# A change to a kernel

A Trainium2 kernel in raw Bass. Each change is traced through the code before it is run; then its result is given, and at the end why.

## The inputs

From the reference program:

~~~python
D_MODEL = 2048
BATCH = 1
SEQ = 256
DEPTH = 1
HEAD_DIM = 128
N_HEADS_DIFF = 6
N_HEADS_MOBA = 4
N_HEADS_DIL = 6
N_SELF_HEADS = N_HEADS_DIFF + N_HEADS_MOBA + N_HEADS_DIL
W_DIFF = N_HEADS_DIFF * HEAD_DIM
W_MOBA = N_HEADS_MOBA * HEAD_DIM
W_DIL = N_HEADS_DIL * HEAD_DIM
MIX_WIDTH = W_DIFF + W_MOBA + W_DIL
DIFF_QK_DIM = HEAD_DIM // 2
Q_BLOCK = 128
MOBA_BLOCK = 256
MOBA_TOPK = 3
MOBA_Q_CHUNK = 64
DIL_PAIRS = ((128, 1), (512, 4), (2048, 16))
DIL_BLOCK = 128
N_BUCKETS = 32
REL_MAX_DIST = 2048
N_MEM = 256
N_MEM_HEADS = 4
MEM_WIDTH = N_MEM_HEADS * HEAD_DIM
D_FF = 5632
CONV_WIDTH = 3
NORM_EPS = 1e-6
NEG_INF = -1e30
MIX_WIDTH_2 = D_MODEL
NSA_HEADS = 8
NSA_KV_HEADS = 2
HEAD_DIM_2 = MIX_WIDTH_2 // 2 // NSA_HEADS
NSA_WIDTH = NSA_HEADS * HEAD_DIM_2
GQA_GROUP = NSA_HEADS // NSA_KV_HEADS
KV_WIDTH = NSA_KV_HEADS * HEAD_DIM_2
ROPE_DIM = HEAD_DIM_2 // 4
ROPE_THETA = 500000.0
CMP_LEN = 32
CMP_STRIDE = 16
CMP_HIDDEN = 2 * HEAD_DIM_2
SEL_LEN = 64
def setup_inputs(seed=0):
    out = dict(first_inputs(seed))
    for name, value in second_inputs(seed + 1).items():
        if name != "x":
            out[name + "_2"] = value
    return out
def setup_inputs(seed=0):
    import zlib
    import numpy as np
    out = dict(_drawn_inputs(seed))
    spreads = {}
    factors = {'g_mix': 2.874,
     'diff_subln': 4.049,
     'g_cross': 8.0,
     'g_mem': 8.0,
     'g_ffn': 3.803,
     'conv_b': 8.0,
     'ff1_pre_g_2': 4.503,
     'ff1_post_g_2': 6.37,
     'mix_pre_g_2': 3.498,
     'mix_post_g_2': 13.6,
     'cmp_pos_k_2': 8.0,
     'nsa_gate_b_2': 50.085,
     'conv_b_2': 3.144,
     'rg_b_a_2': 54.164,
     'rg_b_i_2': 40.398,
     'attn_out_g_2': 27.918,
     'rec_out_g_2': 27.885,
     'ff2_pre_g_2': 22.925,
     'ff2_post_g_2': 37.391,
     'ple_pre_g_2': 34.612,
     'ple_post_g_2': 25.516,
     'cmp_pos_v_2': 6.571}
    for name, (base, spread) in spreads.items():
        noise = np.random.default_rng([zlib.crc32(name.encode()), seed]).standard_normal(out[name].shape)
        drawn = base * np.exp(spread * noise) if base else spread * noise
        out[name] = __import__('jax').numpy.asarray(drawn.astype(out[name].dtype))
    for name, factor in factors.items():
        out[name] = (out[name] * factor).astype(out[name].dtype)
    return out
~~~

## The kernel

This version passes the check below. Parts that the changes do not touch are left out, as marked.

~~~python
import math
from contextlib import ExitStack
import numpy as np
import concourse.bass as bass
from concourse import mybir
F32 = mybir.dt.float32
F32R = mybir.dt.float32r
I32 = mybir.dt.int32
ALU = mybir.AluOpType
ACT = mybir.ActivationFunctionType
AX_X = mybir.AxisListType.X
P = 128
# ... lines 13 to 19 left out
LEAD = 4
# ... lines 21 to 38 left out
PHASES = [("w_in", 5, 8), ("w_in_b", 7, 8), ("w_out", 4, 8), ("w_ck", 1, 8), ("w_cq", 1, 8), ("w_cv", 1, 8), ("w_co", 4, 2),
# ... lines 40 to 42 left out
PH = {}
_u = _c = 0
for _name, _cbs, _upc in PHASES:
    PH[_name] = dict(name=_name, u0=_u, c0=_c, cbs=_cbs, upc=_upc)
    _u += 84 if _name == "nsa" else _cbs * _upc
    _c += _cbs
# ... lines 49 to 55 stand in the diff
LAG = [3 if h < 6 else 2 for h in HEADS]
OUT_AT = [h if h < 6 else ([42, 43, 6, 7][h - 6] if h < 10 else 36 + h - 10) for h in range(16)]
def place_of(step, after):
# ... lines 59 to 62 left out
def stage_units():
    late = [("w", e, 512 * cb, u) for e, cb in ((1, 3), (2, 4), (3, 1)) for u in range(8)]
    cmp = [("c", c, u) for c in (1, 0) for u in range(8)]
    rec = [("w", 5 + j, 2584 + 512 * j, (u + 4 * (j == 3)) % 8) for j in range(4) for u in range(8)]
    units = [("w", 0, 0, u) for u in range(8)]
# ... lines 68 to 81 stand in the diff
RG_BANKS = [2, 3, 7, 2, 3, 7, 2, 3]
XC_LO = [8, 9, 10, 11, 14, 15, 18, 19]
OUT_GROUPS = [(0, 4), (4, 8), (8, 12), (12, 14), (14, 16)]
# ... lines 85 to 115 left out
class Chain:
# ... lines 117 to 121 left out
    def wait(self):
        self.eng.wait_ge(self.sem, self.n + self.reg)
    def __call__(self, ins):
        self.tick(ins)
        self.wait()
    def enter(self, i, per):
        self.first, self.per, self.reg = self.n, per, i * per
# ... lines 129 to 131 left out
def run_blocks(eng, ph, block, chain=None, per=0, peel=0):
# ... lines 133 to 147 left out
def program(nc, a, out):
    with ExitStack() as ctx:
# ... lines 150 to 166 left out
        OPR = sb("OPR", "op", [P, DC, 2, T], F32R)
        OPF = sb("OPF", "op", [P, 8192])
        HR = sb("HR", "h", [P, FC, 2, T], F32R)
        HF = sb("HF", "h", [P, FC * 512])
# ... lines 171 to 174 left out
        S = sb("S", "s", [P, 2688])
# ... lines 176 to 179 left out
        SM = sb("SM", "sm", [P, 64])
        acc = ctx.enter_context(nc.psum_tensor("acc", [P, 8, 512], F32))
# ... lines 182 to 185 left out
        hi_done, lo_done, units_used = sem("hi_done"), sem("lo_done"), sem("units_used")
        t1_full, acc_free = sem("t1_full"), sem("acc_free")
        xs_hi, xs_lo = sem("xs_hi"), sem("xs_lo")
# ... lines 189 to 191 left out
        tab_loaded, lam_loaded, mem_loaded = sem("tab_loaded"), sem("lam_loaded"), sem("mem_loaded")
# ... lines 193 to 195 left out
        var_ready, rstd_ready = sem("var_ready"), sem("rstd_ready")
# ... lines 197 to 200 left out
        rt_ps, rt_sb, rt_out, bias_loaded = sem("rt_ps"), sem("rt_sb"), sem("rt_out"), sem("bias_loaded")
# ... lines 202 to 226 left out
        r_sig, r_h, y_done = sem("r_sig"), sem("r_h"), sem("y_done")
# ... lines 228 to 259 left out
        NORMS = ["mix", "mem", "cross", "ffn", "final", "ff1_pre", "ff1_post", "mix_pre",
                 "attn", "rec", "mix_post", "ff2_pre", "ff2_post", "ple_pre", "ple_post"]
        N = {n: i for i, n in enumerate(NORMS)}
# ... lines 263 to 272 left out
        XS = {}
# ... lines 274 to 341 left out
        def _(sp):
# ... lines 343 to 392 left out
            for s, unit in enumerate(STAGE):
# ... lines 394 to 399 left out
                elif unit[0] == "g":
# ... lines 401 to 416 left out
            for n, (first, last) in enumerate(OUT_GROUPS):
                sp.wait_ge(out_done, n + 1)
                sp.dma_start(out.rearrange("(c p) t -> p c t", p=P)[:, first:last, :], X[:, first:last, :])\
# ... lines 420 to 422 left out
        def _(pe):
            def stat(name, src, bank=7, wait=True):
                pe.wait_ge(colsum_ready, N[name] + 1)
                pe.wait_ge(ones_set, 3)
                pe.matmul(acc[:, bank, 0:T], ones[:, :], src, start=True, stop=True).then_inc(stat_ready, 1)
                if wait:
                    pe.wait_ge(var_ready, N[name] + 1)
            colsum = S[:, 1024:1280]
# ... lines 431 to 434 left out
            def post_stat(name):
                pe.wait_ge(colsum_ready, N[name] + 1)
                pe.wait_ge(acc_free, last_of(PH[UNDER[name]]))
                pe.matmul(acc[:, post_bank(name), 0:T], ones[:, :], colsum, start=True, stop=False)
# ... lines 439 to 448 left out
                pe.wait_ge(var_ready, N[name] + 1)
            def late_stat(norm, ph):
                pe.wait_ge(acc_free, ph["c0"] + (2 if ph["name"] in PAIRED else 0 if ph["name"] == "ple_gb" else 1))
                pe.wait_ge(colsum_ready, N[norm] + 1)
                pe.wait_ge(ones_set, 3)
                pe.matmul(acc[:, stat_bank(ph), 0:T], ones[:, :], colsum, start=True, stop=True).then_inc(stat_ready, 1)
            def gemm(name, opr, ready, tiles=4, norm=None, after=None, cross=False, half=None):
# ... lines 456 to 458 left out
                late = 0 if name == "ple_gb" else 2 if name in PAIRED else 1
                def block(c, i):
                    paired = name in PAIRED and isinstance(i, int) and c == 0
                    if name in PAIRED and isinstance(i, int) and c == 1:
                        return
# ... lines 464 to 478 stand in the diff
                        for k in range(chunks):
                            if half is not None and v == 0 and paired:
                                pe.wait_ge(xs_lo, half + k + 1)
                            x = opr(chunks * u + k)
                            last = u == ph["upc"] - 1 and k == chunks - 1
                            first = u == 0 and k == 0
                            for t in range(tiles):
# ... lines 486 to 489 left out
                                mm = pe.matmul(acc[:, b + t, 0:T], wl[:, s, col:col + P], x[:, 0, :],
                                               start=False, stop=last and t % 2 == 0)
                                if t % 2 == 1 and not first:
# ... lines 493 to 502 stand in the diff
                    if after:
                        after(c)
# ... lines 505 to 512 stand in the diff
                s = n % SLOTS
                pe.wait_ge(lo_done, n + 1)
                for k in range(2):
                    for t in range(4):
# ... lines 517 to 521 left out
                        mm = pe.matmul(dst, w_lo, ks[k][:, 0, :], start=False, stop=last and k == 1,
                                       skip_group_check=True)
                mm.then_inc(units_used, 1)
# ... lines 525 to 554 left out
            def values(p):
                pe.wait_ge(a_pt, p + 1)
                pe.wait_ge(v_nat, p + 1)
                if p >= 7:
                    pe.wait_ge(xs_lo, XS["attn1"] + 3 + p - 6)
                elif p >= 1:
# ... lines 561 to 580 left out
            for s in range(56):
                g, u = PH["w_in_b"]["c0"] + s // 8, s % 8
                if u == 0:
                    pe.wait_ge(acc_free, g - 1)
                unit(PH["w_in_b"]["u0"] + s, g, [OPR[:, 2 * u + k, :, :] for k in range(2)], u == 0, u == 7)
# ... lines 586 to 599 stand in the diff
            Pm = [S[:, 512 * h:512 * (h + 1)] for h in range(4)]
            PTm = [HF[:, 8192 + 512 * h:8192 + 512 * (h + 1)] for h in range(4)]
            def v_unit(n, u):
# ... lines 603 to 612 left out
                mm.then_inc(units_used, 1)
# ... lines 614 to 631 left out
            def m_values(h):
                pe.wait_ge(m_pt, h + 1)
                if h >= 2:
                    pe.wait_ge(xs_lo, XS["catt"] + h - 1)
# ... lines 636 to 640 left out
            for u in range(8):
                v_unit(PH["w_cv"]["u0"] + u, u)
                if u == 0:
                    pe.wait_ge(rstd_ready, N["mem"] + 1)
# ... lines 645 to 647 left out
                if u - 3 in M_SCORES:
                    m_turn(M_SCORES.index(u - 3))
                if u in M_SCORES:
                    m_scores(M_SCORES.index(u))
# ... lines 652 to 656 left out
            gemm("w_co", lambda k: OPR[:, 4 + k, :, :], lambda u: pe.wait_ge(xs_lo, XS["catt"] + 2 * (u + 1)))
            def from_hidden(f):
                return (lambda k: HR[:, k, :, :]), (lambda u: pe.wait_ge(hid_lo, 11 * f + u // 2 + 1))
            gemm("up", *from_op(XS["ffn"]), half=XS["ffn"], norm="ffn")
            gemm("down", *from_hidden(0))
            post_stat("final")
            gemm("ff1_up", *from_op(XS["ff1"]), half=XS["ff1"], norm="ff1_pre")
# ... lines 664 to 666 left out
            n0, g0 = PH["nsa"]["u0"], PH["nsa"]["c0"]
# ... lines 668 to 671 left out
            def gate_unit(n, g, u):
                s = n % SLOTS
                pe.wait_ge(lo_done, n + 1)
                for k in range(8):
                    x, first, last = OPR[:, 8 * u + k, :, :], u == 0 and k == 0, u == 1 and k == 7
# ... lines 677 to 680 left out
                mm.then_inc(units_used, 1)
            def cmp_unit(n, c, u):
# ... lines 683 to 694 left out
                mm.then_inc(units_used, 1)
            def gate_pairs(n, r):
# ... lines 697 to 699 left out
                for j in range(4):
# ... lines 701 to 704 left out
                    if q >= 3:
                        pe.wait_ge(r_sig, q - 2)
# ... lines 707 to 715 left out
                mm.then_inc(units_used, 1)
# ... lines 717 to 809 left out
            for s, item in enumerate(STAGE):
                n = n0 + s
                if item[0] == "w":
                    _, e, _, u = item
                    first, last = u == (4 if e == 8 else 0), u == (3 if e == 8 else 7)
                    if first:
                        pe.wait_ge(acc_free, g0 + e - 1)
                    unit(n, g0 + e, [OPR[:, 2 * u + k, :, :] for k in range(2)], first, last)
                elif item[0] == "c":
                    cmp_unit(n, item[1], item[2])
                elif item[0] == "g":
# ... lines 821 to 827 left out
                if s == 2:
                    pe.wait_ge(var_ready, N["mix_pre"] + 1)
                rope(s)
                if s in (25, 38):
                    turn_values((25, 38).index(s))
# ... lines 833 to 840 left out
                if s - 4 in NSTART:
                    n_values(NSTART.index(s - 4))
                if s - 3 in NSTART:
                    n_turn(NSTART.index(s - 3))
                if s in NSTART:
                    n_scores(NSTART.index(s))
            for n in range(16):
                c, u = n // 4, n % 4
                if u == 0:
                    pe.wait_ge(acc_free, PH["wo_a"]["c0"] + c - 1)
                pe.wait_ge(xs_lo, XS["nsa"] + 2 * u + 2)
                unit(PH["wo_a"]["u0"] + n, PH["wo_a"]["c0"] + c, [OPR[:, 8 + 2 * u + k, :, :] for k in range(2)],
                     u == 0, u == 3)
                if n == 2:
                    stat("attn", colsum, wait=False)
            for n in range(16):
# ... lines 857 to 859 left out
                pe.wait_ge(xs_lo, XS["nsa"] + 8 + 2 * u + 2)
                unit(PH["wo_r"]["u0"] + n, PH["wo_r"]["c0"] + c, [OPR[:, 2 * u + k, :, :] for k in range(2)],
                     u == 0, u == 3)
                if n == 2:
                    pe.wait_ge(var_ready, N["attn"] + 1)
                    stat("rec", colsum, wait=False)
            pe.wait_ge(var_ready, N["rec"] + 1)
            post_stat("mix_post")
            gemm("ff2_up", *from_op(XS["ff2"]), half=XS["ff2"], norm="ff2_pre")
            gemm("ff2_down", *from_hidden(2))
            post_stat("ff2_post")
            from_p = (lambda k: HR[:, 8 + k, :, :]), (lambda u: pe.wait_ge(xs_lo, XS["p"] + 1))
            gemm("ple_gate", *from_op(XS["ple"]), half=XS["ple"])
            gemm("ple_p", *from_p)
            gemm("ple_gb", *from_op(XS["ple"]), norm="ple_pre")
# ... lines 875 to 877 left out
        def _(act):
            act.dma_start(vec[:, :], a["vec"]).then_inc(vec_loaded, 16)
            act.dma_start(SM[0:24, 56:57], a["gate_b"]).then_inc(gb_loaded, 16)
            act.dma_start(ident[:, :], a["cst"][:, 0:P]).then_inc(cst_loaded, 16)
            act.dma_start(HF[0:32, 0:16], a["table"]).then_inc(tab_loaded, 16)
            act.dma_start(HF[0:32, 512:1024], a["onehot"]).then_inc(tab_loaded, 16)
            act.dma_start(HF[0:16, 1024:1536], a["diag"]).then_inc(tab_loaded, 16)
            act.dma_start(T2[:, 0, :], a["lam"].rearrange("a n -> (a n)").partition_broadcast(P))\
               .then_inc(lam_loaded, 16)
            def split(u, i, upc=0):
                s = u % SLOTS
                act.wait_ge(raw_full[s], i * (2 * upc * 16 // SLOTS) + 16 * (u // SLOTS + 1))
                if u >= SLOTS:
                    act.wait_ge(units_used, i * (2 * upc) + (u - SLOTS + 1))
                act.activation(wh[:, s, :], raw[:, s, :], ACT.Copy).then_inc(hi_done, 1)
            def splits(ph, c, i, first=0, end=None):
                for u in range(first, ph["upc"] if end is None else end):
                    n = ph["u0"] + c * ph["upc"] + u + LEAD
                    if n < UNITS:
                        split(n, i, ph["upc"])
            def take(ph, c, i, tiles=4, used=None):
                g = ph["c0"] + c
                if used is None:
                    act.wait_ge(units_used, i * (2 * ph["upc"]) + (ph["u0"] + (c + 1) * ph["upc"]))
                else:
                    act.wait_ge(units_used, used)
# ... lines 904 to 919 left out
            def take_halves(ph, name):
                g = last_of(ph)
                b = bank_of(g)
                act.wait_ge(units_used, ph["u0"] + ph["cbs"] * ph["upc"])
# ... lines 924 to 926 left out
            def post_squares(name):
                src, done, count = last_quarter(name)
                act.wait_ge(colsum_ready, N[name] + 1)
# ... lines 930 to 959 left out
            def std(name, width=D, bank=7, factor=1.0):
                act.wait_ge(stat_ready, N[name] + 1)
                act.wait_ge(ones_set, 3)
                act.activation(S[:, 2304:2304 + T], acc[:, bank, 0:T], ACT.Sqrt, scale=1.0 / (width * factor * factor),
                               bias=SM[:, 60:61] if factor == 1.0 else SM[:, 61:62]).then_inc(var_ready, 1)
            def prep(src, gain, dst, norm=None, ph=None, sq=None, start=0):
                paired = ph and ph["name"] in PAIRED
# ... lines 967 to 1002 left out
            act.activation(SM[:, LAMS + 2:LAMS + 4], SM[:, LAMS:LAMS + 2], ACT.Exp).then_inc(lam_exp, 1)
# ... lines 1004 to 1010 left out
            gemm("w_in", bias_tiles, norm="mix")
# ... lines 1012 to 1023 left out
            def exps(m):
# ... lines 1025 to 1030 left out
                act.activation(P_sb[m % 2][:, 256:384], S_sb[m % 2][:, 256:384], ACT.Exp,
                               bias=SM[:, NMX + i + 1:NMX + i + 2],
                               accum_out=SM[:, SUM + i + 1:SUM + i + 2]).then_inc(a_p, 1)
# ... lines 1034 to 1074 left out
            for s in range(STEPS):
                split(PH["w_in_b"]["u0"] + s + LEAD, 0)
                attention(s)
                if s == 58:
                    act.wait_ge(a_o, 12)
                    act.dma_start(HF[:, MEMF:MEMF + 4096].rearrange("p (c t) -> p c t", t=T),
                                  a["mem"].rearrange("(c p) t -> p c t", p=P)).then_inc(mem_loaded, 16)
# ... lines 1082 to 1086 left out
                if s == 81:
                    std("mem")
            act.wait_ge(units_used, PH["w_ck"]["u0"])
            prep(lambda c: X[:, c, :], "g_cross", lambda c: HR[:, c, 0, :], "cross", PH["w_ck"], "cross")
            take(PH["w_ck"], 0, 0)
            splits(PH["w_cq"], 0, 0, 0, 4)
            std("cross", bank=(bank_of(PH["w_cq"]["c0"]) + 4) % 8 + 3)
            splits(PH["w_cq"], 0, 0, 4)
# ... lines 1095 to 1097 left out
            def m_exp(h):
                act.wait_ge(m_mx, h + 1)
                i = 2 * (h % 4)
                act.activation(Pm[h][:, 0:T], acc[:, h % 2, 0:T], ACT.Exp, scale=SCALE,
                               bias=SM[:, NMX + i:NMX + i + 1], accum_out=SM[:, SUM + i:SUM + i + 1])
                act.activation(Pm[h][:, T:2 * T], acc[:, h % 2, T:2 * T], ACT.Exp, scale=SCALE,
# ... lines 1104 to 1110 stand in the diff
                    h = M_SCORES.index(u - 3)
                    act.wait_ge(m_tp, h + 1)
                    act.activation(PTm[h], acc[:, 2 + h % 2, :], ACT.Copy).then_inc(m_pt, 1)
            act.wait_ge(units_used, PH["w_co"]["u0"])
            act.wait_ge(m_col, 1)
            act.activation(HF[:, MV + 512:MV + 1024], acc[:, 5, :], ACT.Copy, scale=SM[:, 59:60]).then_inc(m_vnat, 1)
# ... lines 1117 to 1130 stand in the diff
            SIL = S[:, 1024:2048].rearrange("p (c t) -> p c t", t=T)
            def ff_up(name, f, conv, norm):
                ph = PH[name]
# ... lines 1134 to 1155 left out
                def pair(j, i):
                    n = 11 * f + j + 1
                    splits(ph, 2 * j, i, 3 if j == 1 else 0)
                    take(ph, 2 * j, i)
                    if conv:
                        splits(ph, 2 * j + 1, i, 0, 1)
                    silu(j, i, G, n, lambda: splits(ph, 2 * j + 1, i, 1, 3))
                    splits(ph, 2 * j + 1, i, 3 if conv else 0)
# ... lines 1164 to 1181 left out
            split(PH["nsa"]["u0"] + LEAD, 0)
            std("mix_pre", bank=stat_bank(PH["in_c"]))
            n0, g0 = PH["nsa"]["u0"], PH["nsa"]["c0"]
            ptt = HF[:, NPT:NPT + 768].rearrange("p (b n) -> p b n", b=2)
            SEG = [(384, 399), (399, 414), (0, P), (P, 3 * P), (416, 416 + P), (416 + P, 416 + 3 * P)]
            def n_exp(h):
# ... lines 1188 to 1190 left out
                for i, (lo, hi) in enumerate(SEG):
                    e = act.activation(nsa_e[h % 2][:, lo:hi], nsa_s[h % 2][:, lo:hi], ACT.Exp,
                                       bias=SM[:, 8 * (h % 2) + i:8 * (h % 2) + i + 1],
                                       accum_out=SM[:, NSUM[h % 2] + i:NSUM[h % 2] + i + 1])
# ... lines 1195 to 1205 left out
            def gate_sigmoids(r, pairs):
                for j in pairs:
                    q = 4 * r + j
# ... lines 1209 to 1215 stand in the diff
                                           bias=v("rg_b_i_2" if r else "rg_b_a_2", h))
                    e.then_inc(r_sig, 1)
            def attn_hi(c):
                act.wait_ge(n_of, c + 1)
# ... lines 1220 to 1227 stand in the diff
                    act.wait_ge(proj_out, 8)
                    for j, w in enumerate((a["cmp_k_w2_2"], a["cmp_v_w2_2"])):
                        act.dma_start(W2[j].rearrange("p (j n) -> p j n", j=2),
# ... lines 1231 to 1236 left out
                if s == 3:
                    act.wait_ge(sp_e, 1)
                    act.activation(SM[:, SPC[1]:SPC[1] + 8], SM[:, SPC[0]:SPC[0] + 8], ACT.Exp, scale=-1.0)\
# ... lines 1240 to 1242 left out
                if s in (26, 46):
                    c = 1 if s == 26 else 0
                    act.wait_ge(units_used, n0 + s + 1)
                    act.activation(CHID[c], acc[0:30, 4 + c, 0:T], ACT.Gelu_apprx_tanh).then_inc(c_gelu, 1)
                if s == 49:
                    act.wait_ge(gb_loaded, 16)
                    act.wait_ge(acc_free, g0 + 5)
                    act.activation(HFc[0:24, ZG, :], HFc[0:24, ZG, :], ACT.Sigmoid,
                                   bias=SM[0:24, 56:57]).then_inc(gt_sig, 1)
                if s - 4 in NSTART:
                    n_out(NSTART.index(s - 4))
                if s - 3 in NSTART:
                    n_copy(NSTART.index(s - 3))
                if s in NSTART:
                    n_exp(NSTART.index(s))
# ... lines 1258 to 1261 left out
                                       scale=v("conv_w_2", 24 + k), bias=v("conv_b_2", k)).then_inc(r_c0, 1)
                if s - 1 in TAPS:
                    k = TAPS[s - 1]
# ... lines 1265 to 1272 stand in the diff
                    attn_hi(2 * (s - 80) + 1)
            def rec_hi(c):
                act.activation(OPR[:, c, 0, :], XC[:, c, :], ACT.Copy, scale=v("rec_out_g_2", c)).then_inc(xs_hi, 1)
            ph = PH["wo_a"]
            for n in range(16):
                split(ph["u0"] + n + LEAD, 0)
                if n == 2:
                    act.wait_ge(r_la, 1)
                    act.wait_ge(units_used, n0 + 84)
# ... lines 1282 to 1300 left out
            for n in range(16):
                if n < 15:
                    split(ph["u0"] + n + LEAD, 0)
                if n == 2:
                    std("rec", 1024)
# ... lines 1306 to 1317 left out
            def sigmoid(c):
                act.wait_ge(pg_pre, c + 1)
                act.activation(HFc[:, 4 * c:4 * c + 4, :], HFc[:, 4 * c:4 * c + 4, :], ACT.Sigmoid).then_inc(pg_sig, 1)
# ... lines 1321 to 1327 left out
            for c in range(3):
                splits(gp, c, 0)
                take(gp, c, 0)
            splits(gb, 0, 0, 0, 1)
            std("ple_pre", bank=stat_bank(gb))
            splits(gb, 0, 0, 1, 2)
            sigmoid(0)
            splits(gb, 0, 0, 2, 3)
# ... lines 1336 to 1353 left out
        def _(dve):
# ... lines 1355 to 1357 left out
            def split(u, i, upc=0):
                s = u % SLOTS
                dve.wait_ge(hi_done, i * (2 * upc) + (u + 1))
                dve.tensor_tensor(wl[:, s, :], raw[:, s, :], wh[:, s, :].bitcast(F32), ALU.subtract)\
                   .then_inc(lo_done, 1)
            def splits(ph, c, i, first=0, end=None):
                for u in range(first, ph["upc"] if end is None else end):
                    n = ph["u0"] + c * ph["upc"] + u + LEAD
                    if n < UNITS:
                        split(n, i, ph["upc"])
# ... lines 1368 to 1387 left out
            def gemm(name, evac, norm=None, post=None):
                ph = PH[name]
                def block(c, i):
# ... lines 1391 to 1395 left out
                    else:
                        if post and c == 3:
                            last = ph["upc"] - 1
# ... lines 1399 to 1402 left out
                        else:
                            late = 2 if name in PAIRED else 1
# ... lines 1405 to 1473 left out
            def rstd(name, dst=RSTD):
                n = N[name]
                dve.wait_ge(var_ready, n + 1)
# ... lines 1477 to 1487 left out
            def prep(first, src, gain, dst, ph=None, update=None, sq=None, start=0):
                paired = ph and ph["name"] in PAIRED
                for c in range(start, DC):
# ... lines 1491 to 1500 left out
                    dve.scalar_tensor_tensor(dst[:, c, 1, :], src(c), v(gain, c), dst[:, c, 0, :].bitcast(F32),
                                             ALU.mult, ALU.subtract).then_inc(xs_lo, 1)
# ... lines 1503 to 1519 left out
            def post_norm(y, first, gain, done, before=0):
                def update(g, one=None):
# ... lines 1522 to 1533 left out
                    chain.wait()
# ... lines 1535 to 1537 left out
            dve.memset(SM[:, 60:61], EPS).then_inc(ones_set, 1)
            dve.memset(SM[:, 61:62], 4.0 * EPS).then_inc(ones_set, 1)
            dve.memset(ones[:, :], 1.0).then_inc(ones_set, 1)
            dve.wait_ge(vec_loaded, 16)
            for u in range(DC // 2):
                if u % 2 == 0:
                    dve.wait_ge(x_in[u // 2], 16)
                for c in (2 * u, 2 * u + 1):
                    dve.wait_ge(xs_hi, XS["mix"] + c + 1)
                    dve.scalar_tensor_tensor(OPR[:, c, 1, :], X[:, c, :], v("g_mix", c), OPR[:, c, 0, :].bitcast(F32),
                                             ALU.mult, ALU.subtract).then_inc(xs_lo, 1)
                split(u, 0)
            dve.wait_ge(rt_ps, 1)
            dve.wait_ge(tab_loaded, 48)
# ... lines 1552 to 1561 left out
            dve.tensor_reduce(SM[:, LAMS:LAMS + 2], prod, AX_X, ALU.add).then_inc(lam_sum, 1)
# ... lines 1563 to 1568 left out
            def add_bias(m):
# ... lines 1570 to 1578 left out
                dve.tensor_reduce(SM[:, i + 1:i + 2], s[:, 256:384], AX_X, ALU.max, negate=True)\
# ... lines 1580 to 1585 left out
            def normalize(p):
                if p >= 1:
                    dve.wait_ge(a_tp, p)
                for n, m in enumerate(maps_of[p]):
                    dve.wait_ge(a_p, m + 1)
                    i = 2 * (m % 4)
                    r = SM[:, RZ + i:RZ + i + 2]
                    chain(dve.reciprocal(r, SM[:, SUM + i:SUM + i + 2]))
# ... lines 1594 to 1599 left out
                    else:
                        chain(dve.tensor_scalar(r, r, SM[:, NEGLAM:NEGLAM + 1], None, ALU.mult))
# ... lines 1602 to 1606 left out
            def o_lo(p):
                if p >= 6:
                    at = OUT_AT[HEADS[p]]
                    dve.wait_ge(xs_hi, XS["attn1"] + 3 + p - 5)
                    dve.tensor_tensor(HR[:, at, 1, :], acc[:, 7, 0:T][:, ::-1],
                                      HR[:, at, 0, :].bitcast(F32), ALU.subtract).then_inc(xs_lo, 1)
            def sub_norm(step):
# ... lines 1614 to 1618 left out
                for j in range(3):
# ... lines 1620 to 1629 left out
                    if step == 33 + 3 * j:
                        dve.wait_ge(xs_hi, XS["attn1"] + j + 1)
                        dve.tensor_tensor(HR[:, 2 * j:2 * j + 2, 1, :], sq.rearrange("p (c t) -> p c t", t=T),
                                          HR[:, 2 * j:2 * j + 2, 0, :].bitcast(F32), ALU.subtract).then_inc(xs_lo, 1)
            def evac_in(e):
                g, cb = PH["w_in_b"]["c0"] + e, LATE_COLS[e]
                dve.wait_ge(units_used, PH["w_in_b"]["u0"] + 8 * e + 8)
                dve.tensor_tensor(HFc[:, 4 * cb:4 * cb + 4, :], shared_tiles(g), bc(RSTD[:, :], 4), ALU.mult)\
                   .then_inc(acc_free, 1)
            def evac_out(c, s):
                dve.wait_ge(units_used, PH["w_out"]["u0"] + s + 1)
                x = X[:, 4 * c:4 * c + 4, :]
                dve.tensor_tensor(x, shared_tiles(PH["w_out"]["c0"] + c), x, ALU.add).then_inc(acc_free, 1)
# ... lines 1643 to 1650 stand in the diff
                p = place_of(s, lambda p: 0)
                if p is not None:
                    add_bias(maps_of[p][0])
                split(PH["w_in_b"]["u0"] + s + LEAD, 0)
# ... lines 1655 to 1663 left out
                if 72 <= s < 80:
                    for k in (2 * (s - 72), 2 * (s - 72) + 1):
                        dve.wait_ge(xs_hi, XS["mem"] + k + 1)
                        dve.scalar_tensor_tensor(OPR[:, k, 1, :], HF[:, MEMF + k * T:MEMF + (k + 1) * T], v("g_mem", k),
                                                 OPR[:, k, 0, :].bitcast(F32), ALU.mult, ALU.subtract).then_inc(xs_lo, 1)
                if s == 79:
                    fold("mem")
                if s == 81:
                    rstd("mem", RSTDM)
            prep(XS["cross"], lambda c: X[:, c, :], "g_cross", HR, PH["w_ck"], sq="cross")
# ... lines 1674 to 1676 left out
            splits(PH["w_cq"], 0, 0, 0, 4)
            rstd("cross")
            splits(PH["w_cq"], 0, 0, 4)
            scaled(MQ, RSTD, 6)(PH["w_cq"], 0, 0)
            Pm = [S[:, 512 * h:512 * (h + 1)] for h in range(4)]
            def m_max(h):
                dve.wait_ge(m_s, h + 1)
                i = NMX + 2 * h
                chain(dve.tensor_reduce(SM[:, i:i + 2], acc[:, h % 2, :].rearrange("p (t k) -> p t k", t=2), AX_X,
                                        ALU.max, negate=True))
                dve.tensor_scalar(SM[:, i:i + 2], SM[:, i:i + 2], SCALE, None, ALU.mult).then_inc(m_mx, 1)
            def m_normalize(h):
                dve.wait_ge(m_p, h + 1)
                r = SM[:, RZ + 2 * h:RZ + 2 * h + 2]
                chain(dve.reciprocal(r, SM[:, SUM + 2 * h:SUM + 2 * h + 2]))
                chain.tick(dve.tensor_scalar(Pm[h][:, 0:T], Pm[h][:, 0:T], r[:, 0:1], None, ALU.mult))
                dve.tensor_scalar(Pm[h][:, T:2 * T], Pm[h][:, T:2 * T], r[:, 1:2], None, ALU.mult).then_inc(m_pn, 1)
            for u in range(8):
                if u == 1:
                    dve.wait_ge(m_ctp, 1)
                    dve.tensor_copy(SM[:, 58:60], acc[:, 6, 0:T].rearrange("p (t n) -> p t n", t=2)[:, :, 0])\
                       .then_inc(m_col, 1)
                if u - 2 in M_SCORES:
# ... lines 1700 to 1706 stand in the diff
            for h in range(4):
# ... lines 1708 to 1722 stand in the diff
            def ff_up(name, f, conv, norm):
                ph = PH[name]
                def taps(j, i, gate, n, between):
# ... lines 1726 to 1732 left out
                    chain.wait()
# ... lines 1734 to 1754 left out
                def pair(j, i):
                    n = 11 * f + j + 1
                    splits(ph, 2 * j, i, 3 if j == 1 else 0)
# ... lines 1758 to 1760 left out
                    if conv:
                        splits(ph, 2 * j + 1, i, 0, 1)
                        taps(j, i, G, n, lambda: splits(ph, 2 * j + 1, i, 1, 2))
                    splits(ph, 2 * j + 1, i, 2 if conv else 0)
# ... lines 1765 to 1797 left out
            n0, g0 = PH["nsa"]["u0"], PH["nsa"]["c0"]
# ... lines 1799 to 1871 left out
            def n_max(h):
# ... lines 1873 to 1877 left out
                chain.wait()
# ... lines 1879 to 1906 left out
            def evac_stage(e, step):
                dve.wait_ge(units_used, n0 + step + 1)
# ... lines 1909 to 1911 left out
            def attn_lo(c):
                dve.wait_ge(xs_hi, XS["nsa"] + c + 1)
                dve.scalar_tensor_tensor(OPR[:, 8 + c, 1, :], HFc[:, OF + c, :], v("attn_out_g_2", c),
                                         OPR[:, 8 + c, 0, :].bitcast(F32), ALU.mult, ALU.subtract)\
                   .then_inc(xs_lo, 1)
            dve.memset(CBRT[:, :, 960:CBW].bitcast(F32), 0.0).then_inc(cb_zero, 1)
            dve.wait_ge(proj_out, 8)
            for s in range(84):
# ... lines 1920 to 1924 left out
                if s - 1 in NSTART:
                    n_weights(NSTART.index(s - 1))
                if s in NSTART:
                    n_max(NSTART.index(s))
                if s > 0:
                    split(n0 + s + LEAD, 0)
# ... lines 1931 to 1936 left out
                if s - 1 in TURNS_OF_ROPE:
                    rotate(*TURNS_OF_ROPE[s - 1])
# ... lines 1939 to 1944 left out
                if s in (26, 39):
                    b = (26, 39).index(s)
# ... lines 1947 to 1961 left out
                    tap(k, 3).then_inc(r_xc, 1)
                if s - 2 in TAPS:
# ... lines 1964 to 1976 stand in the diff
                    attn_lo(2 * (s - 81) + 1)
            def recurrence(n):
# ... lines 1979 to 1987 left out
                if n == 10:
                    chain.wait()
# ... lines 1990 to 1999 left out
            for n in range(16):
                if n in (5, 7, 11, 15):
                    c = (5, 7, 11, 15).index(n)
                    dve.wait_ge(units_used, ph["u0"] + 4 * c + 4)
# ... lines 2004 to 2008 left out
                split(ph["u0"] + n + LEAD, 0)
# ... lines 2010 to 2015 left out
                if n >= 12:
                    for c in (2 * (n - 12), 2 * (n - 12) + 1):
                        dve.wait_ge(xs_hi, XS["nsa"] + 8 + c + 1)
                        dve.scalar_tensor_tensor(OPR[:, c, 1, :], XC[:, c, :], v("rec_out_g_2", c),
                                                 OPR[:, c, 0, :].bitcast(F32), ALU.mult, ALU.subtract)\
                           .then_inc(xs_lo, 1)
            fold("rec", HFc[:, OF + 12:OF + 16, :])
# ... lines 2023 to 2033 left out
            for n in range(16):
                if n == 13:
                    early_fold("mix_post")
                if n % 4 == 3:
                    c = n // 4
                    dve.wait_ge(units_used, ph["u0"] + n + 1)
# ... lines 2040 to 2059 left out
            dve.wait_ge(xs_hi, XS["p"] + 1)
            dve.tensor_tensor(HR[:, 8:10, 1, :], HF[:, 12288:12800].rearrange("p (c t) -> p c t", t=T),
                              HR[:, 8:10, 0, :].bitcast(F32), ALU.subtract).then_inc(xs_lo, 1)
# ... lines 2063 to 2108 left out
            for n, (first, last) in enumerate(OUT_GROUPS):
# ... lines 2110 to 2114 left out
                dve.tensor_tensor(X[:, first:last, :], X[:, first:last, :], T2[:, 0:k, :], ALU.add).then_inc(out_done, 1)
        @block.gpsimd
        def _(gp):
# ... lines 2118 to 2120 left out
            def squares(name, groups, ready, first, step=1):
                n = N[name]
                if n >= 1:
                    gp.wait_ge(var_ready, n)
# ... lines 2125 to 2138 left out
            gp.wait_ge(xs_lo, XS["attn1"] + 13)
# ... lines 2140 to 2143 left out
            gp.wait_ge(r_sig, 8)
# ... lines 2145 to 2177 left out
~~~

## The check

Each version is built for the chip and then run in the instruction-level simulator with its race detector on. The run must end, and the outputs must be finite and agree with the reference within bounds. A version can fail by a data race, a semaphore race, a deadlock, NaN or inf, wrong values, a read of memory that it has not written, or a refusal by the build. The simulator fills memory that was never written with NaN and refuses most reads of bytes that still belong to an earlier tile.

## Change 1, to the kernel above

~~~diff
--- before.py
+++ after.py
@@ -49,7 +49,7 @@
 UNITS = _u
 LATE_COLS = [7, 8, 9, 10, 11, 5, 6]
 OUT_UNITS = ([(0, r) for r in (0, 1, 2, 5, 6, 7)] + [(1, r) for r in (0, 1, 2, 5, 6, 7)]
-             + [(0, 3), (0, 4), (1, 3), (1, 4)] + [(2, r) for r in range(8)] + [(3, r) for r in range(8)])
+             + [(0, 3), (1, 3), (0, 4), (1, 4)] + [(2, r) for r in range(8)] + [(3, r) for r in range(8)])
 STEPS = 56 + 32
 HEADS = [0, 1, 2, 3, 4, 5, 10, 11, 12, 13, 14, 15, 6, 7, 8, 9]
 START = [1, 5, 9, 13, 17, 21, 41, 43, 46, 48, 51, 53, 57, 59, 62, 64]
@@ -68,14 +68,14 @@
     for i in range(8):
         units += [late[3 * i], cmp[2 * i], late[3 * i + 1], cmp[2 * i + 1], late[3 * i + 2]]
     units += [("g", 0), ("g", 1)]
-    return units + rec[:25] + [("r", 0), rec[25], ("r", 1)] + rec[26:]
+    return units + rec[:29] + [("r", 0), rec[29], ("r", 1)] + rec[30:]
 STAGE = stage_units()
 M_SCORES = [1, 2, 3, 4]
 PAIRED = ["up", "ff1_up", "ff2_up", "ple_gate"]
 STAGE_DST = [0, 12, 16, 4, 20, 21, 25, 29, 33]
 STAGE_END = {7: 0, 20: 1, 33: 2, 47: 3, 49: 4, 57: 5, 65: 6, 73: 7, 83: 8}
 assert all(STAGE[k][0] in "wg" and (STAGE[k][0] == "g" or STAGE[k][1] == e) for k, e in STAGE_END.items())
-TURNS_OF_ROPE = {3: (0, 8, 6), 10: (1, 0, 7), 12: (2, 2, 6), 23: (3, 12, 7), 36: (4, 16, 6), 53: (5, 4, 7), 55: (6, 6, 7)}
+TURNS_OF_ROPE = {3: (0, 8, 6), 10: (1, 0, 7), 12: (2, 2, 6), 23: (3, 12, 7), 36: (4, 16, 6), 53: (5, 4, 7), 56: (6, 6, 7)}
 NSTART = [50, 54, 58, 62, 66, 70, 74, 78]
 CONV0 = {58: (0, 1), 59: (2, 3), 66: (4, 5), 67: (6, 7)}
 TAPS = {60: 0, 61: 1, 62: 2, 63: 3, 68: 4, 69: 5, 70: 6, 71: 7}
@@ -464,15 +464,15 @@
                     g = ph["c0"] + c
                     if g == 1:
                         pe.wait_ge(rt_sb, 1)
-                    if paired:
-                        pe.wait_ge(acc_free, g)
-                    elif g >= 2:
+                    if g >= 2:
                         pe.wait_ge(acc_free, i * 2 + (g - 1))
                     for v in range(2 * ph["upc"] if paired else ph["upc"]):
                         b = bank_of(g + v % 2) if paired else bank_of(g)
                         u = v // 2 if paired else v
                         n = ph["u0"] + c * ph["upc"] + v
                         s = n % SLOTS
+                        if paired and v == 1:
+                            pe.wait_ge(acc_free, g)
                         if half is None or v > 0 or not paired:
                             ready(u)
                         pe.wait_ge(lo_done, i * (2 * ph["upc"]) + (n + 1))
@@ -493,10 +493,14 @@
                                     mm = pe.matmul(acc[:, b + t, :], wh[:, s, col:col + P], x,
                                                    start=False, stop=last)
                         mm.then_inc(units_used, 1)
+                        if g == 0 and u == 3:
+                            pe.wait_ge(tab_loaded, 48)
+                            pe.matmul(acc[0:16, 2, :], HF[0:32, 0:16], HF[0:32, 512:1024], start=True, stop=True)\
+                              .then_inc(rt_ps, 1)
                         if cross and u == 3:
                             pe.wait_ge(acc_free, ph["c0"])
                             stat("cross", colsum, bank=(bank_of(ph["c0"]) + 4) % 8 + 3, wait=False)
-                        if norm and isinstance(i, int) and c == late and u == 1:
+                        if norm and isinstance(i, int) and c == late and u == (2 if name == "w_in" else 1):
                             late_stat(norm, ph)
                     if norm and isinstance(i, int) and c == late:
                         pe.wait_ge(var_ready, N[norm] + 1)
@@ -505,8 +509,6 @@
                 run_blocks(pe, ph, block, peel=2 if after or name in PAIRED else 1 if norm else 0)
             def from_op(first, per_unit=2):
                 return (lambda k: OPR[:, k, :, :]), (lambda u: pe.wait_ge(xs_lo, first + per_unit * (u + 1)))
-            pe.wait_ge(tab_loaded, 48)
-            pe.matmul(acc[0:16, 2, :], HF[0:32, 0:16], HF[0:32, 512:1024], start=True, stop=True).then_inc(rt_ps, 1)
             gemm("w_in", *from_op(XS["mix"]), norm="mix")
             pe.wait_ge(cst_loaded, 16)
             def unit(n, g, ks, first, last):
@@ -586,14 +588,15 @@
                 attention(s)
             for s, (c, r) in enumerate(OUT_UNITS):
                 g = PH["w_out"]["c0"] + c
-                first, last = s in (0, 6, 16, 24), s in (13, 15, 23, 31)
+                first, last = s in (0, 6, 16, 24), s in (14, 15, 23, 31)
                 if first:
                     pe.wait_ge(acc_free, g - 1)
-                pe.wait_ge(xs_lo, XS["attn1"] + (13 if r in (3, 4) else 9 if r >= 5 else 3))
+                pe.wait_ge(xs_lo, XS["attn1"] + (13 if r == 4 else 11 if r == 3 else 9 if r >= 5 else 3))
                 unit(PH["w_out"]["u0"] + s, g, [HR[:, OUT_AT[2 * r + k], :, :] for k in range(2)], first, last)
                 attention(56 + s)
                 if s == 25:
-                    stat("mem", colsum)
+                    stat("mem", colsum, wait=False)
+            pe.wait_ge(var_ready, N["mem"] + 1)
             gemm("w_ck", lambda k: OPR[:, k, :, :], lambda u: pe.wait_ge(xs_lo, XS["mem"] + 16))
             gemm("w_cq", lambda k: HR[:, k, :, :], lambda u: pe.wait_ge(xs_lo, XS["cross"] + 2 * (u + 1)), cross=True)
             mv = HF[:, MV:MV + 1024].rearrange("p (t h d) -> p h t d", t=2, h=4)
@@ -1104,7 +1107,8 @@
                                bias=SM[:, NMX + i + 1:NMX + i + 2],
                                accum_out=SM[:, SUM + i + 1:SUM + i + 2]).then_inc(m_p, 1)
             for u in range(8):
-                split(PH["w_cv"]["u0"] + u + LEAD, 0)
+                if u < 7:
+                    split(PH["w_cv"]["u0"] + u + LEAD, 0)
                 if u in M_SCORES:
                     m_exp(M_SCORES.index(u))
                 if u - 3 in M_SCORES:
@@ -1117,14 +1121,16 @@
             for h in range(4):
                 act.wait_ge(m_o, h + 1)
                 act.activation(OPR[:, 4 + h, 0, :], acc[:, 6 + h % 2, 0:T], ACT.Copy).then_inc(xs_hi, 1)
+            split(PH["w_cv"]["u0"] + 7 + LEAD, 0)
             ph = PH["w_co"]
             for c in range(4):
-                splits(ph, c, 0)
+                splits(ph, c, 0, 0, 1 if c == 3 else 2)
                 if c >= 2:
                     act.wait_ge(ssq_src, SRC["ffn"] + 1)
                     for k in (2 * c - 4, 2 * c - 3):
                         act.activation(OPR[:, k, 0, :], X[:, k, :], ACT.Copy, scale=v("g_ffn", k)).then_inc(xs_hi, 1)
                 take(ph, c, 0)
+            splits(ph, 3, 0, 1)
             square("ffn", 0)
             prep(lambda c: X[:, c, :], "g_ffn", lambda c: OPR[:, c, 0, :], "ffn", PH["up"], "ffn", start=4)
             G = S[:, 0:1024].rearrange("p (c t) -> p c t", t=T)
@@ -1209,7 +1215,7 @@
                     if j < 3:
                         act.wait_ge(r_ps, 3 * r + j + 1)
                     else:
-                        act.wait_ge(units_used, n0 + (76, 78)[r])
+                        act.wait_ge(units_used, n0 + (80, 82)[r])
                     for t in range(2):
                         h = 2 * j + t
                         e = act.activation((IX if r else LA)[:, h, :], acc[:, RG_BANKS[q], t * T:(t + 1) * T], ACT.Sigmoid,
@@ -1220,8 +1226,10 @@
                 act.activation(OPR[:, 8 + c, 0, :], HFc[:, OF + c, :], ACT.Copy, scale=v("attn_out_g_2", c))\
                    .then_inc(xs_hi, 1)
             for s in range(84):
-                if s in (75, 77):
-                    gate_sigmoids((75, 77).index(s), (0, 1, 2))
+                if s == 79:
+                    act.activation(SM[:, 62:63], SM[:, 60:61], ACT.Sigmoid)
+                if s in (79, 81):
+                    gate_sigmoids((79, 81).index(s), (0, 1, 2))
                 if s > 0:
                     split(n0 + s + LEAD, 0)
                 if s == 2:
@@ -1265,8 +1273,8 @@
                     act.wait_ge(r_xc, k + 1)
                     act.wait_ge(rope_done, 7)
                     act.activation(XCH[k], XC[:, k, :], ACT.Copy).then_inc(xc_hi, 1)
-                if s in (75, 77):
-                    gate_sigmoids((75, 77).index(s), (3,))
+                if s in (79, 81):
+                    gate_sigmoids((79, 81).index(s), (3,))
                 if s >= 80:
                     act.wait_ge(units_used, n0 + 80)
                     attn_hi(2 * (s - 80))
@@ -1643,8 +1651,8 @@
             for s in range(STEPS):
                 if s < 56 and s % 8 == 7:
                     evac_in(s // 8)
-                if s - 56 in (13, 15, 23, 31):
-                    evac_out((13, 15, 23, 31).index(s - 56), s - 56)
+                if s - 56 in (14, 15, 23, 31):
+                    evac_out((14, 15, 23, 31).index(s - 56), s - 56)
                 p = place_of(s, lambda p: LAG[p] - 1)
                 if p is not None:
                     normalize(p)
@@ -1700,7 +1708,8 @@
                     m_normalize(M_SCORES.index(u - 2))
                 if u in M_SCORES:
                     m_max(M_SCORES.index(u))
-                split(PH["w_cv"]["u0"] + u + LEAD, 0)
+                if u < 7:
+                    split(PH["w_cv"]["u0"] + u + LEAD, 0)
             dve.wait_ge(units_used, PH["w_co"]["u0"])
             dve.wait_ge(m_col, 1)
             dve.tensor_scalar(HF[:, MV:MV + 512], acc[:, 4, :], SM[:, 58:59], None, ALU.mult).then_inc(acc_free, 1)
@@ -1708,15 +1717,17 @@
                 dve.wait_ge(xs_hi, XS["catt"] + h + 1)
                 dve.tensor_tensor(OPR[:, 4 + h, 1, :], acc[:, 6 + h % 2, 0:T], OPR[:, 4 + h, 0, :].bitcast(F32),
                                   ALU.subtract).then_inc(xs_lo, 1)
+            split(PH["w_cv"]["u0"] + 7 + LEAD, 0)
             ph = PH["w_co"]
             for c in range(4):
-                splits(ph, c, 0)
+                splits(ph, c, 0, 0, 1 if c == 3 else 2)
                 if c >= 2:
                     for k in (2 * c - 4, 2 * c - 3):
                         dve.wait_ge(xs_hi, XS["ffn"] + k + 1)
                         dve.scalar_tensor_tensor(OPR[:, k, 1, :], X[:, k, :], v("g_ffn", k), OPR[:, k, 0, :].bitcast(F32),
                                                  ALU.mult, ALU.subtract).then_inc(xs_lo, 1)
                 residual("ffn")(ph, c, 0)
+            splits(ph, 3, 0, 1)
             prep_x(XS["ffn"], "g_ffn", PH["up"], "ffn", start=4)
             G = S[:, 0:1024].rearrange("p (c t) -> p c t", t=T)
             SIL = S[:, 1024:2048].rearrange("p (c t) -> p c t", t=T)
@@ -1964,13 +1975,13 @@
                     k = TAPS[s - 2]
                     dve.wait_ge(xc_hi, k + 1)
                     dve.tensor_tensor(XCL[k], XC[:, k, :], XCH[k].bitcast(F32), ALU.subtract).then_inc(xc_lo, 1)
-                if s in (80, 82):
+                if s in (82, 83):
                     dve.wait_ge(r_sig, 4)
-                    for c in range(2 * (s - 80), 2 * (s - 80) + 4):
+                    for c in range(4 * (s - 82), 4 * (s - 82) + 4):
                         ins = dve.tensor_scalar(LA[:, c, :], LA[:, c, :], s_[:, c:c + 1], None, ALU.mult)
                         if c < 7:
                             chain.tick(ins)
-                    if s == 82:
+                    if s == 83:
                         ins.then_inc(r_la, 1)
                 if s >= 81:
                     attn_lo(2 * (s - 81))
~~~

### Trace

1. Hunks in order.
- OUT_UNITS: swaps two entries, so positions 12..15 become (0,3),(1,3),(0,4),(1,4).
- stage_units: the "r" items move four places later. TURNS_OF_ROPE key 55 becomes 56.
- PE gemm: the paired `acc_free >= g` wait moves from before v=0 to v=1; v=0 now waits `g-1`.
- PE gemm: the table matmul (bank 2, `rt_ps`) moves inside w_in at g==0, u==3; the w_in late statistic moves from u==1 to u==2.
- w_out: last set becomes (14,15,23,31); r==3 waits +11; the mem statistic no longer waits, and `var_ready` is waited before w_ck.
- ACT/DVE w_cv and w_co: splits are redistributed.
- ACT: gate_sigmoids move to 79/81, with thresholds 80/82, and a warm Sigmoid into SM[:,62:63].
- DVE: evac_out at (14,15,...); the LA multiply moves to 82, 83.

2. OUT_UNITS. Positions: c=0 at 0-5, 12, 14; c=1 at 6-11, 13, 15. The last of c=0 is 14 and of c=1 is 15, matching `(14, 15, 23, 31)`. evac_out(0,14) waits `units_used >= u0+15`, which is right. Weight unit order follows OUT_UNITS if the host packing or SP list uses that constant; the lines that load w_out are left out. Can r=3 be read at s=12 under +11? r=3 reads OUT_AT[6], OUT_AT[7] = 42, 43; r=4 reads heads 8, 9 at places 6, 7. HEADS order puts heads 6,7,8,9 at p=12..15. o_lo(p) waits `xs_hi >= XS["attn1"]+3+p-5` and raises one `xs_lo` each for p>=6; p=6 gives +4, so p=13 gives +11. Heads 6 and 7 are p=12, 13, reaching +11. r>=5 needs heads 10..15, p=6..11, +9. The new threshold is exact.

3. Could waiting for PE's own attention deadlock there? START for p=13 is 59, LAG 2, so its values step is 62, i.e. s=6 of w_out; p=15 starts at 64, values at 67 = s=11. All values precede s=12 on PE (step 68). OUT slots 6 and 7 are written by heads 8, 9; r=3 does not touch them. Closed by `START`.

4. mem statistic: `stat("mem", colsum, wait=False)` at s=25, bank 7. The DVE fold("mem") is at step 79 (s=23), ACT std at 81 (s=25). Units 26..31 then run without waiting. Does w_out c=3 (24..31) or w_ck use bank 7? Attention used bank 7 for values; `shared_tiles` are two-tile banks, left out. Before, after the stat PE wrote the same c=3 banks, concurrently only with nothing reading bank 7. Now ACT reads bank 7 while PE writes units 26-31 of group w_out c=3. In w_in_b, attention runs beside the groups, and values use acc[:,7,...] throughout; so the units' groups must avoid 7 while attention runs there. `acc[:, 7, 0:T]` in o_lo at up to step 68 overlaps c=0,1 groups; c=3 shares parity with c=1 if banks alternate. The shared_tiles lines are left out, but evidence is that bank 7 is clear. Then `var_ready` before w_ck restores the order.
Deadlock on the stat's wait? ACT std at 81 follows split(81+LEAD), needing `units_used` of an earlier unit only. Fine.

5. gemm paired wait. For paired, c==0, g=c0, v=0 writes bank_of(g); v=1 writes bank_of(g+1). Odd v writes the second group, even the first. Non-paired groups wait `g-1`, i.e. all but the immediately previous group evacuated: two sets of four banks alternate. After a gemm phase, group g reuses the banks of g-2, evacuated when acc_free reaches g-1. Group g+1 reuses the banks of g-1, evacuated at acc_free = g. v=1 waits g before any matmul. Exactly right provided acc_free counts in order. For `ple_gate` and others, g>=2 holds. Is `i*2` term relevant? paired requires `isinstance(i, int)`, and peeled i is 0 presumably, since post-peel i is a register; the `lo_done` wait uses `i * (2*upc)`, with i=0 in the peel.

6. But post_stat: `post_stat(name)` before ff1_up and so on writes post_bank(name), waiting `acc_free >= last_of(PH[UNDER])`. Then the gemm "up" following w_co has no post_stat; ff1_up follows post_stat("final"), ff2_up follows post_stat("mix_post"), ple_gate follows post_stat("ff2_post"). post_stat ends in `pe.wait_ge(var_ready, N[name] + 1)`, so the variance has been read from its bank before the gemm. Yet the last quarter: post_bank lies where? The statistic needs acc_free = last_of, that is all but the last group evacuated, so post_bank is in the other set: the set of bank_of(g) for the new g. var_ready guards it. Closed. The new v=0 unit waits ready(u) as `xs_lo` only if half is None or v>0; with half it waits per k. Values for the new phase's operands depend on DVE writing, which follow evacuation of the last group or not; PE being earlier causes no cycle, since it waits less.

7. Do v=0 matmuls collide with anything reading the set of g-2? `take_halves` reads the last group g-1's banks (b = bank_of(last)). That is the other set. stat("cross") bank is `(bank_of(c0)+4)%8+3`, not a paired phase. late_stat for paired waits `c0+2`, uses stat_bank. Closed.

8. Table matmul. It now sits in the v loop of w_in's block at g==0, u==3: after u=3's matmuls into bank_of(0)..+3. It writes acc[0:16, 2, :] with start=True. bank_of(0): if g=0 uses banks 0-3, the group in banks 0..3 accumulates, with bank 2 the third tile. A start=True there clears quadrant bits 0-31 in bank 2 and overwrites data. If bank_of(0) is 4, bank 2 is free. Which? bank_of is left out. Evidence: before, rt_ps ran ahead of w_in, and `if g == 1: pe.wait_ge(rt_sb, 1)` guards group 1, since group 1 reuses bank 2 after the table copy reads it. So group 1 uses banks 0-3 and group 0 banks 4-7. Group 0 never waited rt_sb, so bank 2 belongs to group 1. Closed by that wait.

9. Does the moved matmul deadlock or change order? DVE, after the first eight splits (u in range(8)), waits `rt_ps >= 1`. SLOTS and LEAD: splits at start cover units 0..7 in DVE `range(DC // 2)` = 8; LEAD is 4, though, and take/split uses u0+u+LEAD, so start splits ought to be... split(u) for u in 0..7; `splits` with LEAD=4 would cover n=4 onward, the left-out lines presumably start at 4 for c=0. Split 4.. on DVE needs hi_done from ACT, which needs slots: `if u >= SLOTS: units_used >= u-SLOTS+1`. PE u=3 needs lo_done 4 and xs_lo XS["mix"]+8, both given by DVE's first four trips. If SLOTS is 4, split(7) needs units_used 4, PE done with u=3, whose then_inc precedes the table matmul. No cycle. tab_loaded is waited on PE. HF[0:32,0:16] must remain intact until then: HF is overwritten by evac of w_in group output, after group 0's 8 units; and late. X load or other HF writes before are unseen. DVE waits rt_ps before its later work. ACT: does it write HF before rt_ps? ACT take(w_in,0) waits units_used of 8, after rt_ps issue in PE order; matmul complete in order. Closed.

10. has i loop: `g == 0` when i is register? w_in has c0=0 with peel 1 (norm), `i` peeled is 0; if a rolled loop existed for w_in, c could be 0 or 1 with g 0 again; the code already compared `g == 1` that way. run_blocks is left out; w_in has cbs=5. With peel=1 pairs, blocks c=0,1 peeled; any rolled block would start at c=2, with g>=2. The late statistic for w_in is c==late=1, u==2: late_stat waits `acc_free >= c0+1` = 1 and var_ready after the block. ACT std("mix") waits stat_ready; ACT splits around it: does ACT put std before the split that PE needs for u==2? If ACT ran split(n for u=0,1) then std, PE at c=1,u=2 (n=10) needs lo_done 11, i.e. split(10), made by the end of c=0. Splits made up to n=11 by the end of c=0, so u=2 is served regardless. Closed for w_in.

11. The stat bank for w_in: stat_bank(ph) in the other set; evacuated g=0 gives acc_free 1. Does evacuating group 0 need rstd of mix? For w_in late=1 and acc_free 1 is waited already in the same way. Same.

12. w_cv/w_co splits. Old order: w_cv u=0..7 gives n = w_cv.u0+4..+11, i.e. all of w_cv 4..7 and w_co units 0..3. w_co has 4 blocks of 2: n = w_co.u0+4..11; new: u=7's split (w_co unit 3) is moved after the m_o copies; then c=0,1,2 split 2, c=3 splits 1, the rest after take. PE: w_co unit 3 is needed after m_values; m_values on PE do not depend on that split; M phases end before w_co gemm. Both ACT and DVE reorder alike, so hi_done order holds. take(ph,3) waits units_used = w_co.u0+8; needs splits of w_co units to 7: c=0,1 give 4..7. Good. The final split (up unit 3) comes after. PE up v=0..2 need it not; v=3 waits. No cycle: residual(c=3) on DVE waits take units. DVE split(u0+11) waits hi_done, ACT does it before square("ffn"). Does m_o on PE wait for something after? ACT m_o copies precede; fine. DVE waits `acc_free` inc etc. before, then xs_hi; fine.

13. The stage: "r" items. rec has 32 units. Units list before rec: 8+40+2=50. rec[:29] fills 50..78, ("r",0) at 79, rec[29] 80, ("r",1) 81, rec[30:] 82,83. STAGE_END 57, 65, 73, 83: rec[7] at 57, rec[23] at 73, rec[31] at 83. Fine. Previously r at 75, 77, thresholds 76, 78; now 80, 82: step 79 done means units_used n0+80. Matches. STAGE_END asserts hold.

14. gate_pairs on PE at r: `if q >= 3: pe.wait_ge(r_sig, q - 2)`. r_sig increments once per pair t? `e.then_inc(r_sig,1)` once per pair. ACT at s=79: pairs 0,1,2, then split(79), then pair 3 waiting units_used 80. PE q=3 in r=0 waits r_sig 1: ACT gate_sigmoids(0) waits r_ps>=1. ACT s=79 precedes split(83) i.e. n0+79+4; PE needs at s=79 lo_done n0+80, made earlier. At s=80 ACT needs `units_used >= n0+80` for attn_hi; PE r=0 then finishes. RG_BANKS 2,3,7: do rec units e=8 (from s=74 on, first at u==4) and attention n_* use these? NSTART last 78: n_scores at 78, n_turn at 81, n_values at 82. Old: r at 75, 77 between NSTART 74 (scores 74, turn 77, values 78) and 78. New: r at 79 and 81, scores at 78, turn at 81, values at 82. The relative offsets repeat: 75-74=1, 77-74=3; 79-78=1, 81-78=3. Same phase inside the head period, so bank ownership is unchanged relative to the head; head parity (h%2) differs: 74 is h=6, 78 is h=7. n_scores/n_turn banks are in left-out lines. e=8 group parity is unchanged.

15. Question: does parity hurt? SM uses `8 * (h % 2)`, nsa_s[h % 2] is a set of scores; if nsa_s are PSUM or SBUF is unseen. RG banks 2, 3, 7 were chosen with h=6 in flight after NSTART 74 and head 7 starting at 78 after r. Those lines are left out, so no guess; the r(0) item's own bank waits are likewise left out.

16. DVE: LA multiply needs `r_sig >= 4`, at 82 now, c 0..3, at 83 c 4..7: `4*(82-82)`=0..3, 4..7. Good; formerly 80: 0..3, 82: `2*2`=4..7. r_la on c=7 at 83. Deadlock: DVE at 82 waits ACT's s=79 pair 3; ACT then needs units_used 80; PE s=79 needs DVE split at 79-LEAD. Fine. Does ACT s=80 attn_hi wait n_of c+1, for c=0,1; DVE attn_lo at s>=81 gives 6 channels; n_out(7) at s=82 on ACT. PE rolled order independent. ACT at s=81: gate_sigmoids(1) pairs 0,1,2 wait r_ps 4..6; PE r=1 at s=81 q=4..7 waits r_sig 2..5; ACT supplied 4 by s=79 and 5 in s=81. Before s=81 PE item, PE n_turn(7) comes after the item at s=81; ACT's n_copy at 81 after. DVE n_weights(7) at s=79 waits n_exp(7), ACT s=78. Fine. r_sig reads on DVE: LA[4..7] at 83 needs LA's pairs 2,3, covered by r_sig 4. PE's r=1 pairs write the bank pool only.

17. Warm write SM[:,62:63] from SM[:,60:61]: reads EPS, set by memset under ones_set, which std awaited on ACT earlier. Does 62 collide? Visible SM use includes 56:57, 58:60, 60, 61, with 62 free; SM has 64 columns; offsets such as LAMS, RZ, SPC, NSUM are left out. SPC/LAMS offsets unseen; NSUM too. ACT write with no waiter: a later reader or writer elsewhere is unseen. Legal: ACT SBUF to SBUF.

18. TURNS_OF_ROPE key 56: STAGE_DST and rotation on DVE at s-1=56, s=57; on PE rope(s) at 56; rope_done 7 is waited by ACT at s-1 in TAPS, s=61. Group e=4/5 context: turn (6,6,7) bank 7. Old 53 and 55, with NSTART 54: scores at 54, turn 57, values 58. Key 56 is before n_turn(1) at 57. Head 0: scores 50, turn 53, values 54. At 53 the earlier rope turn shares the step n_turn; 55 was free of NSTA; 56 lies two after scores. CONV0 at 58 on ACT and TAPS at 60 follow rotate at 57; XCH writes await `rope_done`. n_scores(2) at 58 needs K/Q roped, the seventh tile pair 6 (heads 6 and 7 queries), used by later heads. Fine if bank 7 waits hold, which are left out.

19. Weighing. Riskiest access: the table matmul's start in bank 2, closed by `if g == 1: pe.wait_ge(rt_sb, 1)`; next, the paired block entering on `acc_free >= g-1`, closed for its odd units by the new wait at v==1. Every printed wait agrees with its count. Left-out lines about gate banks, head parity and the w_out loading are the remaining risk. The forecast is a pass.

Verdict before the run: it passes the check (chance of passing: 70 in 100).

### Result

The version failed with a data race.

~~~text
PsumBankConflict: PSUM bank conflict (core 0): PE WRITE(acc) and the earlier Activation READ(acc) both use PSUM bank 3, partitions 0-31, and nothing orders them: the earlier instruction is Activation instruction #1309 and engine PE is only synchronized with Activation instructions through #1307.
Prior Instruction I-18107 : ACT Activation out=[dt.float32@HF_56_set+16976:[[22528, 128], [1, 256]]] in=[dt.float32@acc_set+1792:[[4096, 128], [1, 256]], dt.float32@vec_57_set+376:[[529, 128], [1, 1]], 1, 0] func=ActivationFunctionType.Sigmoid  update:S[r_sig]++1
Current Instruction I-12159 :  PE Matmult out=[dt.float32@acc_set+1536:[[4096, 128], [1, 256]]] in=[dt.float32r@OPR_53_set+4096:[[8192, 128], [1, 256]], dt.float32r@wh_50_set+256:[[4096, 128], [1, 128]]] start_tensor_calc=True stop_tensor_calc=False tile_size=(128, 128) tile_position=(0, 0) 
~~~

## Why change 1 failed

Another version passed the same check. Against the failing version:

~~~diff
--- before.py
+++ after.py
@@ -847,6 +847,7 @@
                     n_turn(NSTART.index(s - 3))
                 if s in NSTART:
                     n_scores(NSTART.index(s))
+            pe.wait_ge(r_sig, 8)
             for n in range(16):
                 c, u = n // 4, n % 4
                 if u == 0:
~~~

The message pairs a `PE Matmult` starting a group in bank 3 (`acc_set+1536`, 3 x 512) with a Sigmoid on ACT that reads the same bank (`acc_set+1792`) and raises `r_sig`. `OPR_53_set+4096` is chunk 8, so the matmul is in the first unit of the `wo_a` loop (group e = 8 also starts on chunk 8, but at s = 74, before the gates). `RG_BANKS` gives bank 3 to q = 1, 4, 7; the reader is very likely the second half of q = 7, `gate_sigmoids(1, (3,))`, now at s = 81.

Before that matmul PE waits for `lo_done` of a unit that ACT split at s = 80, for `xs_lo` from `attn_hi` of s = 80, and for `acc_free`. In ACT's order none of these follows the q = 7 sigmoids. The latest link, likely `n_copy(7)` at s = 81, stands just before them, which fits "through #1307" against #1309. PE's only printed `r_sig` wait stops at `q - 2` = 5.

In the kernel before the change this pair ran at s = 77, ahead of the splits and `attn_hi` at s = 80 that `wo_a` waits for.

`pe.wait_ge(r_sig, 8)` is met by the last pair's increment, so it cures the race. The rule is the message's, and the Trainium skill's PSUM page states it too: a TensorE write and a ScalarE read of one bank and quadrant at once collide. A chip would be exposed whenever the two overlap; not run.

The trace in hindsight. Steps 14 and 16 stopped short. Step 14 quoted `if q >= 3: pe.wait_ge(r_sig, q - 2)` and compared the gates with the heads around them, but never asked who next writes banks 2, 3 and 7 after q = 5, 6, 7, which that wait leaves uncovered. Step 16 checked `r_sig` only for DVE and for deadlock.

The `wo_a` loop was visited by no step. Its printed waits at n = 0, `acc_free`, `xs_lo` at `2 * u + 2` with u = 0 and the split of unit n0 + 84 done at s = 80, set beside ACT's order at s = 81 (`n_copy`, then `gate_sigmoids(..., (3,))`, then `attn_hi`), show that none of these waits needs ACT to have passed q = 7. The move from 77 to 81 took away the later ACT work that had covered it.

Step 19's "Every printed wait agrees with its count" tested counts, not whether each moved PSUM read is followed by a wait. Step 4's claim that bank 7 is clear was inferred; the passing version keeps that edit.

To carry over. When a PSUM read is moved later on its engine, find the next TensorE write to that bank and check that one of its waits is met only after the read; an order once given by later work on the reading engine may be lost.
